# A change to a kernel

A Trainium2 kernel in raw Bass. Each change is traced through the code before it is run; then its result is given, and at the end why.

## The inputs

From the reference program:

~~~python
D_MODEL = 1024
BATCH = 1
SEQ = 256
DEPTH = 2
N_MIXERS = 2
N_GLA_LAYERS = (DEPTH + 1) // 2
N_SB_LAYERS = DEPTH // 2
D_FF = 2816
EPS = 1e-6
GLA_HEADS = 4
GLA_DK = D_MODEL // 2
GLA_DV = D_MODEL
GLA_HK = GLA_DK // GLA_HEADS
GLA_HV = GLA_DV // GLA_HEADS
GLA_GATE_RANK = 16
GLA_GATE_TAU = 16.0
GLA_CHUNK = 64
GLA_IN_COLS = GLA_DK + GLA_DK + GLA_DV + GLA_DV + GLA_GATE_RANK
SB_HEADS = 16
SB_HD = D_MODEL // SB_HEADS
SB_QBLOCK = 128
SB_IN_COLS = 3 * D_MODEL
DEPTH_2 = 1
D_MIX = D_MODEL
D_CONV = D_MIX // 2
D_ATTN = D_MIX - D_CONV
CONV_WIDTH = 3
CONV_GROUPS = 8
HEAD_DIM = 64
V_DIM = 2 * HEAD_DIM
N_HEADS = D_ATTN // V_DIM
Q_WIDTH = N_HEADS * 2 * HEAD_DIM
D_IN = 3 * D_CONV + 2 * Q_WIDTH + N_HEADS * V_DIM
Q_BLOCK = 128
N_EXPERT_GROUPS = 4
EXPERTS_PER_GROUP = 8
TOP_K = 2
D_EXPERT = D_MODEL // 2
_drawn_inputs = setup_inputs
def setup_inputs(seed=0):
    out = dict(first_inputs(seed))
    for name, value in second_inputs(seed + 1).items():
        if name != "x":
            out[name + "_2"] = value
    return out
def setup_inputs(seed=0):
    import zlib
    import numpy as np
    out = dict(_drawn_inputs(seed))
    spreads = {}
    factors = {'conv_out_g_2': 12.511,
     'q_norm_g_2': 4.094,
     'k_norm_g_2': 4.936,
     'lambda_k2_2': 3.907,
     'attn_subln_g_2': 13.408,
     'lambda_q1_2': 2.948,
     'ffn_norm_g_2': 5.352}
    for name, (base, spread) in spreads.items():
        noise = np.random.default_rng([zlib.crc32(name.encode()), seed]).standard_normal(out[name].shape)
        drawn = base * np.exp(spread * noise) if base else spread * noise
        out[name] = __import__('jax').numpy.asarray(drawn.astype(out[name].dtype))
    for name, factor in factors.items():
        out[name] = (out[name] * factor).astype(out[name].dtype)
    return out
~~~

## The kernel

This version passes the check below. Parts that the changes do not touch are left out, as marked.

~~~python
from contextlib import ExitStack
import numpy as np
import concourse.bass as bass
from concourse import mybir
F32 = mybir.dt.float32
F32R = mybir.dt.float32r
I32 = mybir.dt.int32
U32 = mybir.dt.uint32
ALU = mybir.AluOpType
ACT = mybir.ActivationFunctionType
AX = mybir.AxisListType.X
P = 128
TOKENS = 256
TT = TOKENS // P
D = 1024
KD = D // P
EPS = 1e-6
BANK = 512
# ... lines 19 to 22 left out
N_CHUNKS = D_FF // CHUNK
FFN_PIECES = 3 * N_CHUNKS
IN_CHUNKS = 6
# ... lines 26 to 30 left out
GLA_COLS = IN_CHUNKS * BANK + GLA_RANK
# ... lines 32 to 37 left out
DA_HEADS, DA_HD, DA_V = 4, 64, 128
D_CONV = 512
# ... lines 40 to 42 left out
NEG = -1e30
GROUPS, PER_GROUP, EXPERTS = 4, 8, 32
# ... lines 45 to 55 left out
FIRST_PIECE = {}
# ... lines 57 to 62 left out
def build(nc, t, out):
    ctx = ExitStack()
    with ctx:
# ... lines 66 to 85 left out
        proj = sb("proj", [P, TT, GLA_COLS])
# ... lines 87 to 93 left out
        rstd = sb("rstd", [P, TT])
# ... lines 95 to 115 left out
            def take(self, n):
                self.at += n
                assert self.at <= SCRATCH, self.at
                return scratch[:, self.at - n:self.at]
        psum = ctx.enter_context(nc.psum_tensor("psum", [P, 8, BANK], F32))
        def banks(a, n=1):
            return psum[:, a:a + n, :].rearrange("p b n -> p (b n)")
# ... lines 123 to 133 left out
        pool_step, dve_step, act_step = sem("pool_step"), sem("dve_step"), sem("act_step")
# ... lines 135 to 138 left out
        x_half, x6_ready, squares, rstd_ready, h_ready = (sem(n) for n in ("x_half", "x6_ready", "squares", "rstd_ready",
# ... lines 140 to 145 left out
        in_first, in_copied = sem("in_first"), [sem("in_copied0"), sem("in_copied1")]
        g = {n: sem("gla_" + n) for n in ("rank", "rank_sb", "rankT", "rankT_sb", "z", "z_read", "ln", "qkT", "q_sb",
                                          "k_sb", "diff", "decay", "scaled", "scores", "kept", "out", "sq", "silu", "summed", "roots")}
        s = {n: sem("sb_" + n) for n in ("consts", "qT", "kT", "q_sb", "k_sb", "z", "masked", "ln", "sp", "sums", "w")}
        m = {n: sem("mix_" + n) for n in ("cleared", "lam", "lam_exp", "sq", "sum", "root", "qk", "qkT", "qk_sb", "dots", "bias",
                                          "exp", "a", "aT", "aT_sb", "u", "shifted", "conv", "out")}
# ... lines 152 to 158 stand in the diff
        ffns = [(t[f"ffn{1 + i % 2}_w_gate"][i // 2], t[f"ffn{1 + i % 2}_w_up"][i // 2],
                 t[f"ffn{1 + i % 2}_w_down"][i // 2]) for i in range(4)]
        gain_rows = [t["mix_norm"], t["ffn2_norm"], t["attn_norm_g_2"], t["ffn_norm_g_2"]]
# ... lines 162 to 174 left out
        def piece_loads(sp, p, r, parts):
            if p >= RING or not isinstance(r, int):
                sp.wait_ge(split, p - RING + 1 + scales_with(r, 3))
            for dst, src in parts:
                sp.dma_start(dst, src).then_inc(landed_of(p, r)[0], 16)
        def round_piece(act, p, r=0):
# ... lines 181 to 183 left out
            act.activation(high[:, p % RING, :], raw_of(p), ACT.Copy).then_inc(rounded, 1)
        def split_piece(dve, p, r=0):
            dve.wait_ge(rounded, p + 1 + scales_with(r, 3))
            dve.tensor_tensor(low[:, p % RING, :], raw_of(p), high[:, p % RING, :].bitcast(F32),
                              ALU.subtract).then_inc(split, 1)
# ... lines 189 to 192 left out
        def gate_up_parts(p, w_gate, w_up, half, col):
            dst = raw_of(p).rearrange("p (k n) -> p k n", k=4)
# ... lines 195 to 197 left out
        def down_parts(p, w_down, row):
            dst = raw_of(p).rearrange("p (k n) -> p k n", k=2)
            src = w_down[bass.ds(row, 2 * P), :].rearrange("(k p) n -> p k n", p=P)
            return [(dst[:, i, :], src[:, i, :]) for i in range(2)]
        def in_parts(p, w, half, n, name):
            if name == "sb_in" and n < SB_QK_CHUNKS:
                dst = raw_of(p).rearrange("p (k n) -> p k n", k=4)
# ... lines 205 to 207 left out
            dst = raw_of(p).rearrange("p (k n) -> p k n", k=4)
# ... lines 209 to 266 left out
        def root_act(act, k, tt=1):
# ... lines 268 to 270 left out
        def rstd_dve(dve, k, tt=1):
# ... lines 272 to 274 left out
        def have_rstd(eng, k, tt=1):
            eng.wait_ge(rstd_ready, root_no(k, tt) + 1)
# ... lines 277 to 279 left out
        def normed_x(dve, k, tt):
            dve.wait_ge(gain_loaded, 32)
            have_rstd(dve, k, tt)
            wait_x(dve, k, tt, 1)
            to = x if k == 6 else h
            dve.scalar_tensor_tensor(to[:, tt, :], x[:, tt, :], rstd[:, tt:tt + 1], gain[:, 0 if k == 6 else 1, :], ALU.mult,
                                     ALU.mult).then_inc(x6_ready if k == 6 else h_ready, 1)
# ... lines 287 to 415 left out
        def down_tile(pe, p, tt, start=False):
# ... lines 417 to 426 left out
        AS = N_CHUNKS + 1
# ... lines 428 to 561 left out
        IN_ORDER = ["gla_in", "sb_in", "mix_in"]
# ... lines 563 to 911 left out
        OUT_BANK = [7, 4, 5, 6]
# ... lines 913 to 928 left out
        def sb_pe(pe):
# ... lines 930 to 963 left out
            def outs(j):
                pe.wait_ge(s["w"], SB_UNITS if j else 2)
                for c in in_copied:
                    pe.wait_ge(c, done + (5 if j < 2 else 6))
                dst = banks(OUT_BANK[j])
                for i in range(2):
                    u = 2 * j + i
                    w = by_head(sw[u])
                    for late in range(2):
                        for a in range(UNIT):
                            v = proj[:, late, SB_V + (UNIT * u + a) * SB_HD:SB_V + (UNIT * u + a + 1) * SB_HD]
                            at = i * TOKENS
                            to = dst[a * SB_HD:(a + 1) * SB_HD, at + late * P:at + TOKENS]
                            src = w[:, a, TOKENS:HEAD_COLS] if late else w[:, a, 0:TOKENS]
                            ins = pe.matmul(to, v, src, start=i == 0 and not late, stop=bool(late), skip_group_check=True)
                ins.then_inc(turned, 1)
# ... lines 980 to 1001 left out
        def sb_act(act, step):
            b, done = FIRST_PIECE["sb_in"], IN_CHUNKS * IN_ORDER.index("sb_in")
# ... lines 1004 to 1017 left out
            for n in range(IN_CHUNKS):
# ... lines 1019 to 1029 left out
                act.activation(proj[:, 0, n * BANK:(n + 1) * BANK], banks((2 * n) % 3), ACT.Copy,
                               scale=rstd[:, 0:1]).then_inc(in_copied[0], 1)
# ... lines 1032 to 1039 left out
        def sb_dve(dve, step):
            b, done = FIRST_PIECE["sb_in"], IN_CHUNKS * IN_ORDER.index("sb_in")
# ... lines 1042 to 1082 left out
        HEAD = 3 * P
        mexp = [area.take(2 * HEAD) for _ in range(2)]
        ma = [area.take(HEAD) for _ in range(2)]
        maT = [area.take(HEAD) for _ in range(DA_HEADS)]
        shifted = [area.take(TT * D_CONV) for _ in range(2)]
        conv_w = area.take(CONV_W * D_CONV)
        conv_gain = area.take(D_CONV)
        params = levels[:, :, :].rearrange("p a n -> p (a n)")
        sub_gain, lam_in = params[:, 128:256], params[:, 256:512]
        XC, BG, CG, QK, VV = 0, D_CONV, 2 * D_CONV, 3 * D_CONV, 5 * D_CONV
# ... lines 1093 to 1103 left out
        def both(off, n):
            return proj[:, :, off:off + n]
        def by_tile(v):
            return v.rearrange("p (a n) -> p a n", a=TT)
        def dot_banks(hd):
            return 3 + 2 * (hd % 2)
        CONV_BANK, ATTN_BANK = [4, 6], [5, 7]
        def mix_pe(pe):
            done = IN_CHUNKS * IN_ORDER.index("mix_in")
# ... lines 1113 to 1115 left out
            def dots(hd):
# ... lines 1117 to 1120 left out
                for c in range(2):
                    rows, dst = slice(DA_HD * c, DA_HD * (c + 1)), banks(dot_banks(hd) + c)
                    pe.matmul(dst[:, 0:P], mqT[rows, at:at + P], mkT[rows, at:at + P], start=True, stop=False,
                              skip_group_check=True)
                for c in range(2):
                    rows, dst = slice(DA_HD * c, DA_HD * (c + 1)), banks(dot_banks(hd) + c)
# ... lines 1127 to 1155 left out
                    turn_a(3)
            def turn_half(tt, j):
                dst = banks((ATTN_BANK if j else CONV_BANK)[tt])
# ... lines 1159 to 1185 stand in the diff
                products(0, 1)
                products(1, 0)
                for tt in range(TT):
                    pe.wait_ge(h_ready, H_AT["mix"] + 2 + tt)
# ... lines 1190 to 1193 left out
        def mix_act(act, step):
            b, done = FIRST_PIECE["mix_in"], IN_CHUNKS * IN_ORDER.index("mix_in")
            def copies(n):
                act.wait_ge(in_first, done + n + 1)
                act.activation(proj[:, 0, columns("mix_in", n)], banks((2 * n) % 3), ACT.Copy,
                               scale=rstd[:, 0:1]).then_inc(in_copied[0], 1)
                act.wait_ge(used, b + 2 * n + 2)
                act.activation(proj[:, 1, columns("mix_in", n)], banks((2 * n + 1) % 3), ACT.Copy,
                               scale=rstd[:, 1:2]).then_inc(in_copied[1], 1)
            def qk_root(i):
                for c in in_copied:
                    act.wait_ge(c, done + i + 1)
                if i:
                    act.wait_ge(m["sum"], i)
                act.activation(by_tile(square[:, :]), both(QK + i * D_CONV, D_CONV), ACT.Square).then_inc(m["sq"], 1)
# ... lines 1209 to 1211 left out
            def turned_qk(i):
# ... lines 1213 to 1215 left out
                act.activation((mqT, mkT)[i], banks(3 + 2 * i, 2), ACT.Copy, scale=(q_gain, k_gain)[i]).then_inc(m["qk_sb"], 1)
# ... lines 1217 to 1226 left out
            def turned_a(hd):
                act.wait_ge(m["aT"], hd + 1)
                act.activation(maT[hd], TURN_X[:, 0:HEAD], ACT.Copy).then_inc(m["aT_sb"], 1)
            def piece(i):
                round_piece(act, b + i)
            def conv_root_act():
                act.wait_ge(m["conv"], 1)
                act.activation(both(XC, D_CONV), both(CG, D_CONV), ACT.Square).then_inc(m["sq"], 1)
                act.wait_ge(m["sum"], 3)
                act.activation(conv_root, conv_sum, ACT.Sqrt, scale=8.0 / D_CONV, bias=eps[:, :]).then_inc(m["root"], 1)
            def high_half(tt, j, number):
                act.wait_ge(turned, 4 * MIX_TURN + number)
                act.activation(turn_bank(hT_high, tt, j), banks((ATTN_BANK if j else CONV_BANK)[tt]).rearrange(
                    "p (k n) -> p k n", n=P), ACT.Copy).then_inc(turn_high, 1)
# ... lines 1241 to 1255 left out
            act.activation(lam[:, 2:4], lam[:, 0:2], ACT.Exp).then_inc(m["lam_exp"], 1)
# ... lines 1257 to 1265 left out
            piece(11)
            copies(4)
            piece(12)
# ... lines 1269 to 1276 stand in the diff
            for tt in range(TT):
                act.wait_ge(m["out"], tt + 1)
                act.activation(square[:, tt * D_CONV:(tt + 1) * D_CONV], banks(ATTN_BANK[tt]), ACT.Square).then_inc(m["sq"], 1)
                act.wait_ge(m["sum"], tt + 4)
                act.activation(out_stat(tt, "root"), out_stat(tt, "sum"), ACT.Sqrt, scale=1.0 / DA_V,
# ... lines 1282 to 1286 left out
        def mix_dve(dve, step):
            b, done = FIRST_PIECE["mix_in"], IN_CHUNKS * IN_ORDER.index("mix_in")
            def piece(i):
                split_piece(dve, b + i)
            def prepare():
# ... lines 1292 to 1295 left out
                dve.tensor_reduce(lam[:, 0:2], lam_in[:, 0:128].rearrange("p (a n) -> p a n", n=DA_HD), AX,
                                  ALU.add).then_inc(m["lam"], 1)
            def qk_norm(i):
                dve.wait_ge(m["sq"], i + 1)
                sums = stat[:, 16 * i:16 * i + 16]
                dve.tensor_reduce(sums, square[:, :].rearrange("p (a n) -> p a n", n=DA_HD), AX, ALU.add).then_inc(m["sum"], 1)
# ... lines 1302 to 1307 left out
            def scores(hd):
                bank = dot_banks(hd)
                top = head_stat(hd, "top")
# ... lines 1311 to 1315 left out
                dve.tensor_scalar(head_stat(hd, "bias"), top, -1.0, None, ALU.mult).then_inc(m["bias"], 1)
            def weights(hd):
# ... lines 1318 to 1324 left out
                parts = ((0, 0, P), (1, P, HEAD))
# ... lines 1326 to 1329 left out
                for tt, lo, hi in parts:
                    second = mexp[hd % 2][:, HEAD + lo:HEAD + hi]
                    ins = dve.scalar_tensor_tensor(ma[hd % 2][:, lo:hi], mexp[hd % 2][:, lo:hi], inverse[:, 2 * tt:2 * tt + 1],
                                                   second, ALU.mult, ALU.add)
# ... lines 1334 to 1342 stand in the diff
                step(dve.tensor_tensor(by_tile(shifted[1]), by_tile(shifted[1]), weight(0), ALU.mult))
                step(dve.tensor_tensor(acc, acc, by_tile(shifted[0]), ALU.add))
                step(dve.tensor_tensor(acc, acc, by_tile(shifted[1]), ALU.add))
                for c in in_copied:
# ... lines 1347 to 1362 stand in the diff
                    "p (k n) -> p k n", n=P), turn_bank(hT_high, tt, j).bitcast(F32), ALU.subtract).then_inc(turn_low, 1)
            piece(2)
            prepare()
            piece(3)
            piece(4)
# ... lines 1368 to 1380 left out
            for c in in_copied:
                dve.wait_ge(c, done + 4)
            scores(2)
            dve.tensor_tensor(both(XC, D_CONV), both(XC, D_CONV), both(CG, D_CONV), ALU.mult).then_inc(m["u"], 1)
            piece(10)
            scores(3)
# ... lines 1387 to 1400 stand in the diff
                                  square[:, tt * D_CONV:(tt + 1) * D_CONV].rearrange("p (a n) -> p a n", n=DA_V), AX,
                                  ALU.add).then_inc(m["sum"], 1)
                dve.wait_ge(m["root"], tt + 4)
                step(dve.reciprocal(out_stat(tt, "inverse"), out_stat(tt, "root")))
                for hd in range(DA_HEADS):
# ... lines 1406 to 1409 left out
                ins.then_inc(h_ready, 1)
# ... lines 1411 to 1414 left out
        def mix_pool(pool, step):
            pool.wait_ge(x_half, half_no(5, 1, 1) + 1)
            pool.memset(shifted[0][0:1, 0:D_CONV], 0.0)
            pool.memset(shifted[1][0:2, 0:D_CONV], 0.0).then_inc(m["cleared"], 1)
# ... lines 1419 to 1421 left out
            for dst, src in loads:
                pool.dma_start(dst, src.partition_broadcast(P)).then_inc(mix_loaded, 16)
# ... lines 1424 to 1427 left out
        def mix_conv_pool(pool, step):
            pool.wait_ge(m["u"], 1)
            for rows in (slice(0, EVEN_ROWS), slice(EVEN_ROWS, P)):
                for i in range(2):
                    n = i + 1
                    stop = min(rows.stop, P - n)
                    pool.dma_start(by_tile(shifted[i])[rows.start + n:stop + n, :, :],
                                   both(XC, D_CONV)[rows.start:stop, :, :]).then_inc(m["shifted"], 16)
            for i in range(2):
                n = i + 1
                for r in range(n):
                    pool.dma_start(shifted[i][r:r + 1, D_CONV:2 * D_CONV],
                                   proj[P - n + r:P - n + r + 1, 0, XC:XC + D_CONV]).then_inc(m["shifted"], 16)
        pa = route_tables[:, :]
        taken = [0]
        def take(n, dt=F32):
            taken[0] += n
            assert taken[0] <= 2 * KD * TOKENS
            v = pa[:, taken[0] - n:taken[0]]
# ... lines 1447 to 1457 stand in the diff
        counts, tiles_of = take(3 * EXPERTS), take(3 * EXPERTS)
        count, rank = counts[:, 0:EXPERTS], counts[:, EXPERTS:]
        over, tile_no = tiles_of[:, 0:EXPERTS], tiles_of[:, EXPERTS:]
        over_to, over_from, tile_base = take(EXPERTS), take(EXPERTS), take(EXPERTS)
        place_in, item = take(TT * EXPERTS), take(TT * EXPERTS)
        chosen = take(2 * TT * EXPERTS)
        item_of, place_of = take(2 * TT), take(2 * TT)
        from_slot, first_slot, too_far = take(2 * TT), take(2 * TT), take(2 * TT)
# ... lines 1466 to 1472 stand in the diff
        batch_x = area.take(KD * P).rearrange("p (k n) -> p k n", n=P)
        batch_y = area.take(D)
        spread = area.take(TOKENS)
        item_gate, item_act, item_aT = area.take(P), area.take(P), area.take(P)
        ROUTE = banks(0)
        CNT = 2 * TT * (GROUPS + EXPERTS)
        experts = [t[f"w_exp_{n}_2"].rearrange("o g e k n -> (o g e) k n") for n in ("gate", "up", "down")]
        BATCH_X = banks(0, 2)
        SPREAD_Y = [banks(2, 2), banks(4, 2)]
        ITEM_GU, ITEM_AT = banks(6)[:, 0:2 * P], banks(6)[:, 2 * P:3 * P]
        ITEM_Y, SPREAD = banks(7)[:, 0:2 * P], banks(7)[:, 2 * P:4 * P]
        QUARTER = D // TILES
        PER_BATCH = 3 * TILES
        def k_of(v, k):
            return v[:, k * TT:(k + 1) * TT]
# ... lines 1488 to 1551 stand in the diff
            step(dve.tensor_scalar(share[:, 0:TT], gap_exp, 1.0, None, ALU.add))
            step(dve.reciprocal(share[:, 0:TT], share[:, 0:TT]))
# ... lines 1554 to 1569 stand in the diff
            step(dve.tensor_scalar(over, over, 0.0, None, ALU.max))
            step(dve.tensor_tensor_scan(over_to, ones[:, 0:EXPERTS], over, 0.0, ALU.mult, ALU.add))
            step(dve.tensor_tensor(over_from, over_to, over, ALU.subtract))
            dve.scalar_tensor_tensor(place_in, tile_no, -float(SLOTS), rank, ALU.mult, ALU.add)
            step(dve.tensor_tensor(tile_base, over_from, iota[:, 0:EXPERTS], ALU.subtract))
# ... lines 1575 to 1596 left out
            for i in range(extra):
                ins = dve.tensor_scalar(batch_over[:, i:i + 1], over_to[:, EXPERTS - 1:EXPERTS], TILES * i + 0.5, None, ALU.is_gt)
            step(ins)
            step(dve.tensor_reduce(plan_f[:, 0:1], batch_over[:, 0:extra], AX, ALU.add))
            step(dve.tensor_scalar(plan_f[:, 0:1], plan_f[:, 0:1], BASE_BATCHES - 1.0, None, ALU.add))
            dve.tensor_copy(plan, plan_f).then_inc(e["plan"], 1)
# ... lines 1603 to 1625 stand in the diff
                for k in range(4 * half, 4 * half + 4):
                    tok = slice(tt * P, (tt + 1) * P)
                    pe.matmul(ROUTE[:, tt * 2 * n:(tt + 1) * 2 * n], hT_high[:, k, tok],
                              router_parts[:, k, :, :].rearrange("p i n -> p (i n)"), start=tt == 0 and k == 0, stop=False,
                              skip_group_check=True)
                    ins = pe.matmul(ROUTE[:, tt * 2 * n:tt * 2 * n + n], hT_low[:, k, tok], router_high[:, k, :],
                                    start=False, stop=False, skip_group_check=True)
                if half == 1 and tt == 1:
                    ins.then_inc(e["logits"], 1)
            first_products(pe, 8, products)
            pe.wait_ge(e["picked"], 1)
            a = [takes_any[:, tt * EXPERTS:(tt + 1) * EXPERTS] for tt in range(TT)]
            for c, terms in enumerate((((ones[:, 0:P], a[0]), (ones[:, 0:P], a[1])), ((strict[:, :], a[0]),),
                                       ((ones[:, 0:P], a[0]), (strict[:, :], a[1])))):
                for i, (lhs, rhs) in enumerate(terms):
                    ins = pe.matmul(ROUTE[:, CNT + c * EXPERTS:CNT + (c + 1) * EXPERTS], lhs, rhs, start=c == 0 and i == 0,
                                    stop=i == len(terms) - 1, skip_group_check=True)
            ins.then_inc(e["ranks"], 1)
        def last_batch(eng):
            eng.wait_ge(e["plan"], 1)
            return eng.value_load(plan[0:1, 0:1], min_val=BASE_BATCHES - 1, max_val=MAX_BATCHES - 1)
# ... lines 1647 to 1658 left out
        def at(b, per, k):
            return b * per + k if isinstance(b, int) else b[0] * per + (b[1] * per + k)
        def pair_parts(i, b, expert):
            if i % 3 == 2:
                dst = pair(i, b).rearrange("p (c n) -> p c n", n=D)
# ... lines 1664 to 1666 left out
            dst = pair(i, b).rearrange("p (w n) -> p w n", w=2)
            return [(dst[:, j, :], experts[j][expert].rearrange("(p k) n -> p k n", k=KD)[:, rows, :].rearrange(
                "p k n -> p (k n)")) for j in range(2)]
        def pair_load(sp, i, b, expert):
            for dst, src in pair_parts(i, b, expert):
                sp.dma_start(dst, src).then_inc(landed_on(i, b), 16)
        def moe_sp(sp):
            sp.wait_ge(h_ready, H_AT["n8"])
# ... lines 1675 to 1707 left out
        def moe_pe(pe):
            route_pe(pe)
            def turn_batch(b):
                pe.wait_ge(e["picks"], at(b, 1, 1))
                for k in range(KD):
                    for tt in range(TT):
                        ins = pe.matmul(BATCH_X[:, k * P:(k + 1) * P],
# ... lines 1715 to 1728 stand in the diff
                        kk = 4 * half + k
                        for c in range(TILES):
                            out_rows = ITEM_GU[c * SLOTS:(c + 1) * SLOTS, :].rearrange("p (w n) -> p w n", w=2)
                            ins = pe.matmul(out_rows, batch_x[:, kk, j * SLOTS:(j + 1) * SLOTS],
                                            w[:, :, k, c * P:(c + 1) * P], start=kk == 0, stop=kk == KD - 1,
                                            skip_group_check=True)
# ... lines 1735 to 1738 left out
            def down(j, b):
# ... lines 1740 to 1746 left out
                for c in range(TILES):
                    for q in range(TILES):
                        ins = pe.matmul(ITEM_Y[q * SLOTS:(q + 1) * SLOTS, :], item_aT[:, c * SLOTS:(c + 1) * SLOTS],
                                        w[:, c, q * QUARTER:(q + 1) * QUARTER], start=c == 0, stop=c == TILES - 1,
                                        skip_group_check=True)
                ins.then_inc(pair_used, 1)
            def scatter(b):
# ... lines 1754 to 1756 left out
                for tt in range(TT):
                    for c in range(2):
                        ins = pe.matmul(SPREAD_Y[tt][:, c * BANK:(c + 1) * BANK], spread[:, tt * P:(tt + 1) * P],
# ... lines 1760 to 1768 stand in the diff
                    down(j, b)
                    if j == 2:
# ... lines 1771 to 1793 stand in the diff
            def result(j, b):
                act.wait_ge(pair_used, b * PER_BATCH + (3 * j + 3))
                for q in range(2):
                    ins = act.activation(batch_y[j * SLOTS:(j + 1) * SLOTS, q * QUARTER:(q + 1) * QUARTER],
                                         ITEM_Y[q * SLOTS:(q + 1) * SLOTS, :], ACT.Copy)
# ... lines 1799 to 1807 left out
        def moe_dve(dve, step):
# ... lines 1809 to 1825 left out
            with dve.Fori(0, n + 1) as b:
# ... lines 1827 to 1831 left out
                for tt in range(TT):
                    dve.wait_ge(e["scattered"], b * TT + (tt + 1))
                    dve.tensor_tensor(x[:, tt, :], SPREAD_Y[tt], x[:, tt, :], ALU.add).then_inc(e["added"], 1)
# ... lines 1835 to 1837 left out
        def _(sp):
# ... lines 1839 to 1852 left out
            for tt in range(TT):
                sp.wait_ge(e["added"], n * TT + (tt + 1))
# ... lines 1855 to 1857 left out
        def _(pool):
            n_steps = [0]
            def step(ins):
                n_steps[0] += 1
                ins.then_inc(pool_step, 1)
                pool.wait_ge(pool_step, n_steps[0])
# ... lines 1864 to 1877 left out
            for dst, src in ((router[:, :, 0:GROUPS], t["w_router_group_2"]), (router[:, :, GROUPS:], t["w_router_expert_2"])):
                pool.dma_start(dst, src[0].rearrange("(k p) n -> p k n", p=P)).then_inc(small_loaded, 16)
# ... lines 1880 to 1904 left out
            def step(ins):
                n_steps[0] += 1
                ins.then_inc(act_step, 1)
                act.wait_ge(act_step, n_steps[0])
# ... lines 1909 to 1939 left out
            def step(ins):
                n_steps[0] += 1
                ins.then_inc(dve_step, 1)
                dve.wait_ge(dve_step, n_steps[0])
# ... lines 1944 to 2006 left out
~~~

## The check

Each version is built for the chip and then run in the instruction-level simulator with its race detector on. The run must end, and the outputs must be finite and agree with the reference within bounds. A version can fail by a data race, a semaphore race, a deadlock, NaN or inf, wrong values, a read of memory that it has not written, or a refusal by the build. The simulator fills memory that was never written with NaN and refuses most reads of bytes that still belong to an earlier tile.

## Change 1, to the kernel above

~~~diff
--- before.py
+++ after.py
@@ -152,7 +152,7 @@
         e = {n: sem("moe_" + n) for n in ("logits", "gexp_in", "gexp", "picked", "ranks", "slots", "plan", "tables",
                                           "pick_parts", "picks", "x_turned", "x_sb", "gate_up", "silu", "act", "a_turned",
                                           "a_sb", "down", "y_act", "y_dve", "shares_turned", "shares_sb", "scattered",
-                                          "added")}
+                                          "added", "counted", "shares")}
         stored_out = sem("stored_out")
         w_in = {"gla_in": t["gla_w_in"][0], "sb_in": t["sb_w_in"][0], "mix_in": t["w_in_2"][0]}
         w_out = {"gla_out": t["gla_w_out"][0], "sb_out": t["sb_w_out"][0], "mix_out": t["w_out_2"][0]}
@@ -1159,27 +1159,26 @@
                 for i in range(4):
                     ins = pe.transpose(dst[:, i * P:(i + 1) * P], h[:, tt, (4 * j + i) * P:(4 * j + i + 1) * P], ident[:, :])
                 ins.then_inc(turned, 1)
-            def outs():
-                for c in in_copied:
-                    pe.wait_ge(c, done + IN_CHUNKS)
+            def outs(tt):
+                pe.wait_ge(in_copied[tt], done + IN_CHUNKS)
                 pe.wait_ge(m["aT_sb"], DA_HEADS)
-                for tt in range(TT):
-                    dst = banks(ATTN_BANK[tt])
-                    for hd in range(DA_HEADS):
-                        a, col = maT[hd], slice(hd * DA_V, (hd + 1) * DA_V)
-                        v0, v1 = (proj[:, i, VV + hd * DA_V:VV + (hd + 1) * DA_V] for i in range(TT))
-                        if tt == 0:
-                            ins = pe.matmul(dst[:, col], a[:, 0:P], v0, start=hd == 0, stop=True, skip_group_check=True)
-                        else:
-                            pe.matmul(dst[:, col], a[:, P:2 * P], v0, start=hd == 0, stop=False, skip_group_check=True)
-                            ins = pe.matmul(dst[:, col], a[:, 2 * P:], v1, start=False, stop=True, skip_group_check=True)
-                    ins.then_inc(m["out"], 1)
+                dst = banks(ATTN_BANK[tt])
+                for hd in range(DA_HEADS):
+                    a, col = maT[hd], slice(hd * DA_V, (hd + 1) * DA_V)
+                    v0, v1 = (proj[:, i, VV + hd * DA_V:VV + (hd + 1) * DA_V] for i in range(TT))
+                    if tt == 0:
+                        ins = pe.matmul(dst[:, col], a[:, 0:P], v0, start=hd == 0, stop=True, skip_group_check=True)
+                    else:
+                        pe.matmul(dst[:, col], a[:, P:2 * P], v0, start=hd == 0, stop=False, skip_group_check=True)
+                        ins = pe.matmul(dst[:, col], a[:, 2 * P:], v1, start=False, stop=True, skip_group_check=True)
+                ins.then_inc(m["out"], 1)
             in_quarters(pe, "mix_in", 7, after)
             def front(products):
+                outs(0)
+                outs(1)
                 pe.wait_ge(h_ready, H_AT["mix"] + 1)
                 for tt in range(TT):
                     turn_half(tt, 0)
-                outs()
                 pe.wait_ge(turn_low, 4 * MIX_TURN + 1)
                 products(0, 0)
                 pe.wait_ge(turn_low, 4 * MIX_TURN + 2)
@@ -1269,8 +1268,8 @@
             turned_a(2)
             turned_a(3)
             piece(13)
+            copies(5)
             conv_root_act()
-            copies(5)
             act.wait_ge(used, b + IN_PIECES)
             for tt in range(TT):
                 high_half(tt, 0, tt + 1)
@@ -1334,9 +1333,11 @@
                 ins.then_inc(m["a"], 1)
             def weight(i):
                 return conv_w[:, i * D_CONV:(i + 1) * D_CONV].rearrange("p (o n) -> p o n", o=1).to_broadcast([P, TT, D_CONV])
+            acc = both(CG, D_CONV)
+            def conv_unshifted():
+                dve.wait_ge(m["u"], 1)
+                dve.tensor_tensor(acc, both(XC, D_CONV), weight(2), ALU.mult)
             def conv():
-                acc = both(CG, D_CONV)
-                dve.tensor_tensor(acc, both(XC, D_CONV), weight(2), ALU.mult)
                 dve.wait_ge(m["shifted"], 7 * 16)
                 dve.wait_ge(m["cleared"], 1)
                 dve.tensor_tensor(by_tile(shifted[0]), by_tile(shifted[0]), weight(1), ALU.mult)
@@ -1347,16 +1348,18 @@
                     dve.wait_ge(c, done + 5)
                 dve.tensor_tensor(acc, acc, both(BG, D_CONV), ALU.mult).then_inc(m["conv"], 1)
             def conv_norm():
+                hc = h[:, :, 0:D_CONV]
+                dve.wait_ge(m["conv"], 1)
+                g_row = conv_gain.rearrange("p (o n) -> p o n", o=1).to_broadcast([P, TT, D_CONV])
+                dve.tensor_tensor(hc, acc, g_row, ALU.mult)
                 dve.wait_ge(m["sq"], 3)
                 dve.tensor_reduce(conv_sum, both(XC, D_CONV).rearrange("p a (b n) -> p a b n", n=D_CONV // 8), AX,
                                   ALU.add).then_inc(m["sum"], 1)
                 dve.wait_ge(m["root"], 3)
                 step(dve.reciprocal(conv_sum, conv_root))
-                v = both(CG, D_CONV).rearrange("p a (b n) -> p a b n", n=D_CONV // 8)
+                v = hc.rearrange("p a (b n) -> p a b n", n=D_CONV // 8)
                 r = conv_sum.rearrange("p (a b o) -> p a b o", a=TT, o=1).to_broadcast([P, TT, 8, D_CONV // 8])
-                step(dve.tensor_tensor(v, v, r, ALU.mult))
-                g_row = conv_gain.rearrange("p (o n) -> p o n", o=1).to_broadcast([P, TT, D_CONV])
-                dve.tensor_tensor(h[:, :, 0:D_CONV], both(CG, D_CONV), g_row, ALU.mult).then_inc(h_ready, 1)
+                dve.tensor_tensor(v, v, r, ALU.mult).then_inc(h_ready, 1)
             def low_half(tt, j, number):
                 dve.wait_ge(turn_high, 4 * MIX_TURN + number)
                 dve.tensor_tensor(turn_bank(hT_low, tt, j), banks((ATTN_BANK if j else CONV_BANK)[tt]).rearrange(
@@ -1387,14 +1390,14 @@
             weights(2)
             weights(3)
             piece(11)
+            conv_unshifted()
             piece(12)
-            dve.wait_ge(m["u"], 1)
             conv()
-            piece(13)
             conv_norm()
             dve.wait_ge(used, b + IN_PIECES)
             for tt in range(TT):
                 low_half(tt, 0, tt + 1)
+            piece(13)
             for tt in range(TT):
                 dve.wait_ge(m["sq"], tt + 4)
                 dve.tensor_reduce(out_stat(tt, "sum"),
@@ -1447,11 +1450,11 @@
             return v if dt is F32 else v.bitcast(dt)
         early = levels[:, :, :].rearrange("p a n -> p (a n)")
         iota, group_pad = early[:, 0:P], early[:, P:P + TT * 8]
-        logits, logits_low = take(TT * (GROUPS + EXPERTS)), take(TT * (GROUPS + EXPERTS))
+        logits = take(TT * (GROUPS + EXPERTS))
         group_top, group_at = take(TT * 8), take(TT * 8, U32)
-        group, group_off = take(TT), take(TT)
+        group, group_other = take(TT), take(TT * GROUPS)
         group_exp, group_gate = take(TT * GROUPS), take(TT)
-        group_hot, group_pick, mine = take(TT * GROUPS), take(TT * EXPERTS), take(TT * PER_GROUP)
+        mine = take(TT * EXPERTS)
         top, top_at, pick = take(TT * 8), take(TT * 8, U32), take(TT * 2)
         gap, gap_exp, share = take(TT), take(TT), take(2 * TT)
         takes, takes_any = take(2 * TT * EXPERTS), take(TT * EXPERTS)
@@ -1466,7 +1469,7 @@
         over_expert, over_test = take(MAX_OVER * EXPERTS), take(MAX_OVER * EXPERTS)
         batch_over = take(4)
         plan_f, plan = take(1 + ITEMS), take(1 + ITEMS, I32)
-        first_hot, second_share = take(TT * P), take(TT * P)
+        hots, weighed = take(2 * TT * P), take(2 * TT * P)
         picks, shares = take(TT * P), take(TT * P)
         area = Area()
         area.take(PAIRS * PAIR - 3 * RING * SLOT)
@@ -1488,64 +1491,52 @@
         def route_dve(dve, step):
             dve.wait_ge(e["tables"], 1)
             dve.memset(group_pad, -3e38)
-            for tt in range(TT):
-                normed_x(dve, 8, tt)
+            normed_x(dve, 8, 0)
             dve.wait_ge(e["logits"], 1)
             dve.memset(plan_f, 0.0)
             n = GROUPS + EXPERTS
             parts = ROUTE[:, 0:CNT].rearrange("p (a i n) -> p a i n", a=TT, i=2)
-            step(dve.tensor_copy(by_tile(logits_low), parts[:, :, 1, :]))
-            have_rstd(dve, 8)
-            for tt in range(TT):
-                c = slice(tt * n, (tt + 1) * n)
-                ins = dve.tensor_tensor(logits[:, c], parts[:, tt, 0, :], logits_low[:, c], ALU.add)
-            step(ins)
-            for tt in range(TT):
-                c = slice(tt * n, (tt + 1) * n)
-                ins = dve.tensor_scalar(logits[:, c], logits[:, c], rstd[:, tt:tt + 1], None, ALU.mult)
-            step(ins)
             lg = by_tile(logits)
-            step(dve.tensor_copy(by_tile(group_pad)[:, :, 0:GROUPS], lg[:, :, 0:GROUPS]))
+            step(dve.tensor_copy(lg, parts[:, :, 1, :]))
+            step(dve.tensor_tensor(by_tile(group_pad)[:, :, 0:GROUPS], parts[:, :, 0, 0:GROUPS], lg[:, :, 0:GROUPS], ALU.add))
             for tt in range(TT):
                 c = slice(8 * tt, 8 * tt + 8)
                 step(dve.max(group_top[:, c], group_pad[:, c]))
                 ins = dve.max_index(group_at[:, c], group_top[:, c], group_pad[:, c])
             step(ins)
             highest = by_tile(group_top)[:, :, 0:1]
-            dve.tensor_tensor(by_tile(group_exp), lg[:, :, 0:GROUPS], highest.to_broadcast([P, TT, GROUPS]),
-                              ALU.subtract).then_inc(e["gexp_in"], 1)
             step(dve.tensor_copy(group, by_tile(group_at)[:, :, 0]))
-            dve.tensor_scalar(group_off, group, float(PER_GROUP), None, ALU.mult)
-            for tt in range(TT):
-                ins = dve.tensor_scalar(group_hot[:, GROUPS * tt:GROUPS * (tt + 1)], iota[:, 0:GROUPS], group[:, tt:tt + 1],
-                                        None, ALU.is_equal)
+            dve.tensor_tensor(lg[:, :, GROUPS:], parts[:, :, 0, GROUPS:], lg[:, :, GROUPS:], ALU.add)
+            for tt in range(TT):
+                ins = dve.tensor_scalar(group_other[:, GROUPS * tt:GROUPS * (tt + 1)], iota[:, 0:GROUPS], group[:, tt:tt + 1],
+                                        NEG, ALU.not_equal, ALU.mult)
             step(ins)
             for tt in range(TT):
-                hot = group_hot[:, GROUPS * tt:GROUPS * (tt + 1)].rearrange("p (g o) -> p g o", o=1)
-                ins = dve.tensor_tensor(group_pick[:, EXPERTS * tt:EXPERTS * (tt + 1)].rearrange("p (g e) -> p g e", g=GROUPS),
+                other = group_other[:, GROUPS * tt:GROUPS * (tt + 1)].rearrange("p (g o) -> p g o", o=1)
+                ins = dve.tensor_tensor(mine[:, EXPERTS * tt:EXPERTS * (tt + 1)].rearrange("p (g e) -> p g e", g=GROUPS),
                                         lg[:, tt, GROUPS:].rearrange("p (g e) -> p g e", g=GROUPS),
-                                        hot.to_broadcast([P, GROUPS, PER_GROUP]), ALU.mult)
+                                        other.to_broadcast([P, GROUPS, PER_GROUP]), ALU.add)
             step(ins)
-            step(dve.tensor_reduce(by_tile(mine), group_pick.rearrange("p (a g e) -> p a e g", a=TT, g=GROUPS), AX, ALU.add))
             for tt in range(TT):
                 c = slice(8 * tt, 8 * tt + 8)
-                step(dve.max(top[:, c], mine[:, c]))
-                ins = dve.max_index(top_at[:, c], top[:, c], mine[:, c])
+                v = mine[:, EXPERTS * tt:EXPERTS * (tt + 1)]
+                step(dve.max(top[:, c], v))
+                ins = dve.max_index(top_at[:, c], top[:, c], v)
             step(ins)
             step(dve.tensor_copy(pick.rearrange("p (k a) -> p a k", k=2), by_tile(top_at)[:, :, 0:2]))
-            dve.tensor_tensor(gap, by_tile(top)[:, :, 1], by_tile(top)[:, :, 0], ALU.subtract).then_inc(e["gexp_in"], 1)
-            for k in range(2):
-                ins = dve.tensor_tensor(k_of(pick, k), k_of(pick, k), group_off, ALU.add)
-            step(ins)
-            for k in range(2):
-                for tt in range(TT):
-                    q = k * TT + tt
-                    ins = dve.tensor_scalar(takes[:, q * EXPERTS:(q + 1) * EXPERTS], iota[:, 0:EXPERTS], pick[:, q:q + 1], None,
-                                            ALU.is_equal)
-            step(ins)
+            def of_choices(v, n):
+                return v.rearrange("p (q o) -> p q o", o=1).to_broadcast([P, 2 * TT, n])
+            def for_choices(v, n):
+                return v.rearrange("p (o n) -> p o n", o=1).to_broadcast([P, 2 * TT, n])
+            step(dve.tensor_tensor(takes.rearrange("p (q n) -> p q n", n=EXPERTS), for_choices(iota[:, 0:EXPERTS], EXPERTS),
+                                   of_choices(pick, EXPERTS), ALU.is_equal))
             half = TT * EXPERTS
             dve.tensor_tensor(takes_any, takes[:, 0:half], takes[:, half:], ALU.add).then_inc(e["picked"], 1)
+            dve.tensor_tensor(by_tile(group_exp), by_tile(group_pad)[:, :, 0:GROUPS],
+                              highest.to_broadcast([P, TT, GROUPS]), ALU.subtract).then_inc(e["gexp_in"], 1)
+            dve.tensor_tensor(gap, by_tile(top)[:, :, 1], by_tile(top)[:, :, 0], ALU.subtract).then_inc(e["gexp_in"], 1)
             dve.tensor_scalar(first_slot, pick, float(SLOTS), None, ALU.mult)
+            normed_x(dve, 8, 1)
             dve.wait_ge(e["gexp"], 2)
             step(dve.tensor_reduce(group_gate, by_tile(group_exp), AX, ALU.add))
             dve.reciprocal(group_gate, group_gate)
@@ -1554,16 +1545,16 @@
             step(dve.tensor_tensor(share[:, 0:TT], share[:, 0:TT], group_gate, ALU.mult))
             step(dve.tensor_tensor(share[:, TT:], share[:, 0:TT], gap_exp, ALU.mult))
             dve.wait_ge(e["ranks"], 1)
-            step(dve.tensor_copy(counts, ROUTE[:, CNT:CNT + 3 * EXPERTS]))
             def at_choice(table, to):
                 step(dve.tensor_tensor(chosen.rearrange("p (k n) -> p k n", k=2), takes.rearrange("p (k n) -> p k n", k=2),
                                        table.rearrange("p (o n) -> p o n", o=1).to_broadcast([P, 2, half]), ALU.mult))
                 step(dve.tensor_reduce(to, chosen.rearrange("p (q n) -> p q n", n=EXPERTS), AX, ALU.add))
-            at_choice(rank, place_of)
+            at_choice(ROUTE[:, CNT + EXPERTS:CNT + 3 * EXPERTS], place_of)
             dve.tensor_tensor(first_slot, first_slot, place_of, ALU.add)
             step(dve.tensor_scalar(too_far, place_of, SLOTS - 0.5, float(P * SLOTS), ALU.is_gt, ALU.mult))
             step(dve.tensor_tensor(from_slot, first_slot, too_far, ALU.add))
             picks_of(dve, 0)
+            dve.wait_ge(e["counted"], 1)
             step(dve.tensor_scalar(count, count, -1.0, None, ALU.add))
             step(dve.tensor_scalar(tiles_of, counts, 1.0 / SLOTS, (1.0 - SLOTS) / (2 * SLOTS), ALU.mult, ALU.add))
             step(dve.tensor_scalar(tiles_of, tiles_of, TO_NEAREST, TO_NEAREST, ALU.add, ALU.subtract))
@@ -1603,23 +1594,21 @@
         def picks_of(dve, i):
             if not isinstance(i, int):
                 dve.tensor_scalar(from_slot, from_slot, -float(P), None, ALU.add).then_inc(e["pick_parts"], 1)
-                dve.wait_ge(e["pick_parts"], i * 2)
-                dve.wait_ge(e["x_turned"], i)
+                dve.wait_ge(e["pick_parts"], i * 3)
+                dve.wait_ge(e["x_turned"], i * 2)
+            def four(v):
+                return v.rearrange("p (q n) -> p q n", n=P)
+            def each(v):
+                return v.rearrange("p (q o) -> p q o", o=1).to_broadcast([P, 2 * TT, P])
+            dve.tensor_tensor(four(hots), iota.rearrange("p (o n) -> p o n", o=1).to_broadcast([P, 2 * TT, P]), each(from_slot),
+                              ALU.is_equal).then_inc(e["pick_parts"], 1)
+            dve.wait_ge(e["pick_parts"], i * 3 + 1)
+            dve.tensor_tensor(picks, hots[:, 0:TT * P], hots[:, TT * P:], ALU.add).then_inc(e["picks"], 1)
+            dve.tensor_tensor(four(weighed), four(hots), each(share), ALU.mult).then_inc(e["pick_parts"], 1)
+            dve.wait_ge(e["pick_parts"], i * 3 + 2)
+            if not isinstance(i, int):
                 dve.wait_ge(e["shares_turned"], i)
-            for tt in range(TT):
-                c = slice(tt * P, (tt + 1) * P)
-                dve.tensor_scalar(first_hot[:, c], iota, from_slot[:, tt:tt + 1], None, ALU.is_equal)
-                ins = dve.tensor_scalar(second_share[:, c], iota, from_slot[:, TT + tt:TT + tt + 1],
-                                        share[:, TT + tt:TT + tt + 1], ALU.is_equal, ALU.mult)
-            ins.then_inc(e["pick_parts"], 1)
-            dve.wait_ge(e["pick_parts"], i * 2 + 1)
-            for tt in range(TT):
-                c = slice(tt * P, (tt + 1) * P)
-                dve.scalar_tensor_tensor(picks[:, c], iota, from_slot[:, TT + tt:TT + tt + 1], first_hot[:, c],
-                                         ALU.is_equal, ALU.add)
-                ins = dve.scalar_tensor_tensor(shares[:, c], first_hot[:, c], share[:, tt:tt + 1], second_share[:, c],
-                                               ALU.mult, ALU.add)
-            ins.then_inc(e["picks"], 1)
+            dve.tensor_tensor(shares, weighed[:, 0:TT * P], weighed[:, TT * P:], ALU.add).then_inc(e["shares"], 1)
         def route_pe(pe):
             n = GROUPS + EXPERTS
             def products(half, tt):
@@ -1715,14 +1704,18 @@
                                         h[:, tt, :].rearrange("p (n k) -> p k n", k=KD)[:, k, :],
                                         picks[:, tt * P:(tt + 1) * P], start=tt == 0, stop=tt == TT - 1,
                                         skip_group_check=True)
-                ins.then_inc(e["x_turned"], 1)
-            def turn_shares():
+                    if k % 4 == 3:
+                        ins.then_inc(e["x_turned"], 1)
+            def turn_shares(b):
+                pe.wait_ge(e["shares"], at(b, 1, 1))
                 for tt in range(TT):
                     ins = pe.transpose(SPREAD[:, tt * P:(tt + 1) * P], shares[:, tt * P:(tt + 1) * P], ident[:, :])
                 ins.then_inc(e["shares_turned"], 1)
             def gate_up(j, b):
                 for half in range(2):
                     i = 3 * j + half
+                    if j == 0:
+                        pe.wait_ge(e["x_sb"], at(b, 2, half + 1))
                     pair_there(pe, i, b)
                     w = pair(i, b).rearrange("p (w k n) -> p w k n", w=2, k=4)
                     for k in range(4):
@@ -1760,9 +1753,10 @@
                                         batch_y[:, c * BANK:(c + 1) * BANK], start=True, stop=True, skip_group_check=True)
                     ins.then_inc(e["scattered"], 1)
             def batch(b, following):
-                pe.wait_ge(e["x_sb"], at(b, 1, 1))
                 for j in range(TILES):
                     gate_up(j, b)
+                    if isinstance(b, int) and j == 0:
+                        turn_shares(b)
                     if j == 1:
                         turn_batch(following)
                     turn_inner(j, b)
@@ -1771,23 +1765,33 @@
                         pe.wait_ge(e["y_act"], at(b, TILES, 3))
                         pe.wait_ge(e["y_dve"], at(b, TILES, 3))
                         pe.wait_ge(e["shares_sb"], at(b, 1, 1))
-                        turn_shares()
+                        turn_shares(following)
                 scatter(b)
             pe.wait_ge(h_ready, H_AT["n8"] + TT)
+            pe.wait_ge(e["counted"], 1)
             turn_batch(0)
-            turn_shares()
             batch(0, 1)
             n = last_batch(pe)
             with pe.Fori(0, n) as c:
                 batch((c, 1), (c, 2))
         def moe_act(act):
+            have_rstd(act, 8)
             act.wait_ge(e["gexp_in"], 1)
-            act.activation(group_exp, group_exp, ACT.Exp).then_inc(e["gexp"], 1)
+            for tt in range(TT):
+                c = slice(GROUPS * tt, GROUPS * (tt + 1))
+                ins = act.activation(group_exp[:, c], group_exp[:, c], ACT.Exp, scale=rstd[:, tt:tt + 1])
+            ins.then_inc(e["gexp"], 1)
             act.wait_ge(e["gexp_in"], 2)
-            act.activation(gap_exp, gap, ACT.Exp).then_inc(e["gexp"], 1)
+            for tt in range(TT):
+                ins = act.activation(gap_exp[:, tt:tt + 1], gap[:, tt:tt + 1], ACT.Exp, scale=rstd[:, tt:tt + 1])
+            ins.then_inc(e["gexp"], 1)
+            act.wait_ge(e["ranks"], 1)
+            act.activation(counts, ROUTE[:, CNT:CNT + 3 * EXPERTS], ACT.Copy).then_inc(e["counted"], 1)
             def rows(i):
-                act.wait_ge(e["x_turned"], i + 1)
-                act.activation(batch_x.rearrange("p k n -> p (k n)"), BATCH_X, ACT.Copy).then_inc(e["x_sb"], 1)
+                for half in range(2):
+                    c = slice(half * BANK, (half + 1) * BANK)
+                    act.wait_ge(e["x_turned"], i * 2 + (half + 1))
+                    act.activation(batch_x.rearrange("p k n -> p (k n)")[:, c], BATCH_X[:, c], ACT.Copy).then_inc(e["x_sb"], 1)
             def silu(j, b):
                 act.wait_ge(pair_used, b * PER_BATCH + (3 * j + 2))
                 act.activation(item_gate, ITEM_GU[:, 0:P], ACT.Silu).then_inc(e["silu"], 1)
~~~

### Trace

1. The hunks, in order.
- Semaphores `moe_counted` and `moe_shares` are added.
- `mix_pe`: `outs` becomes `outs(tt)`, with one `in_copied[tt]` wait each. Both calls move ahead of the `h_ready` wait and `turn_half(tt, 0)`. Banks 5 and 7.
- `mix_act`: `copies(5)` moves before `conv_root_act()`.
- `mix_dve`: `conv_unshifted` is split off. `conv_norm` multiplies by the gain first, into `h[:, :, 0:512]`. `piece(13)` moves after the low halves.
- Tables: `logits_low`, `group_off`, `group_hot` and `group_pick` go; `group_other` comes; `mine` grows to 64; `hots` and `weighed` are 512 each.
- `route_dve`: logits stay unscaled, a mask is added instead of multiplied, `normed_x(8, 1)` comes later, and ranks are read from PSUM.
- `picks_of`: three `pick_parts` per batch, plus `shares`.
- `moe_pe`: two `x_turned` per batch, and `turn_shares(b)` waits on `shares`.
- `moe_act`: scaled exponentials, a copy of the counts, and `rows` in halves.

2. Mix `outs`. Could banks 5 and 7 still have a reader once the `h_ready` wait is no longer in front? Dots of head 3 use `3 + 2 * (3 % 2)` = banks 5 and 6. They feed the weights, then `aT`, then `maT[3]`. `pe.wait_ge(m["aT_sb"], DA_HEADS)` needs the fourth `turned_a`, so those reads and the read of `TURN_X` are over. V: `outs(0)` waits for `in_copied[0]` = done+6. `outs(1)` uses v0 and v1; PE passed the wait for tile 0 earlier and now waits for tile 1. Every V byte it reads is covered.

3. Does `copies(5)` ahead of the conv root make a cycle? It waits for `in_first` done+6 and `used` b+12, that is, input pieces 0 to 11. The Vector queue issues `piece(11)` before either conv part, and PE runs `in_quarters` before `front`. `conv()` needs done+5 only, given by `copies(4)` earlier. Nothing points back. Chunk 5 is outside the XC, BG and CG columns, since conv is allowed to run at done+5.

4. `piece(13)` late: the low halves wait for `turn_high` and `used` b+`IN_PIECES`. The first high halves follow `turned`, which comes from `turn_half(tt, 0)`, placed in front of every output product. No low half in front of `piece(13)` depends on piece 13, so PE may wait for it harmlessly.

5. Conv data. `conv_unshifted` waits for `u` and writes `acc` over CG after the multiply that read CG. The next reader of `acc` is behind `step(... shifted[1] ... weight(0))`. In `conv_norm`, `dve.wait_ge(m["conv"], 1)` covers the read of `acc`. The ACT `Square` reads CG and writes XC, while Vector only reads CG: no overlap. Is `h` still being read? Conv completion needs five chunks copied, hence the projection's transposes done; scores and weights of all heads are earlier too. `hc` is then read by `v * r` behind the stepped reciprocal. Scaling by r after the gain gives the same product, and `h_ready` still rises once.

6. Table space. Float words: logits 72, group top/at 32, group/other 10, exp/gate 10, mine 64, top/at/pick 36, gap and share 8, takes 192, counts and tiles 192, over 96, place/item 128, chosen 128, small ones 20; total 988. The end adds 4 + 1024 + 512 = 1540 plus the plan. `MAX_OVER` and `ITEMS` are in left-out lines; growth is 422 words under an assert at 2\*8\*256 = 4096. With 512 choices in 32-slot tiles, an overflow near 16 would give 1024 more and leave the sum below 4096.

7. Routing values. `parts[:, :, 1, :]` is copied to `lg` with a step, then added to part 0: one PSUM input each, as the Trainium skill's PSUM page demands. Dropping a positive `rstd` keeps order. The mask is `(iota != group) * -1e30`, so the own group adds zero and `max_index` over 32 gives the global expert number; `group_off` is not needed. The exponentials restore the factor by `scale=rstd[:, tt:tt + 1]` on differences, after `have_rstd(act, 8)`. The padding of `group_pad` stays out of `group_exp`, because the slice is `0:GROUPS`. `takes` order q = k\*TT+tt matches `pick` "p (k a)".

8. Does delaying `normed_x(8, 1)` strand anyone? PE reads `h` only after `H_AT["n8"] + TT`, behind `route_pe`, whose `picked` precedes that instruction. ACT increments `gexp` without needing h. No cycle.

9. Bank 0 after `ranks`. ACT reads `ROUTE[:, CNT:CNT + 3 * EXPERTS]`, while Vector reads the last 64 columns in `at_choice`. Both waits are only `ranks` >= 1, so the reads can overlap on one bank and the same quadrants. The bytes are only read, hence no memory hazard. The Trainium skill's PSUM page says that overlapping ScalarE and VectorE reads of one bank and quadrant collide on the chip. Whether the simulator's detector counts read against read is not printed. This stays an open risk. PE's next write there waits for `counted` and, in `turn_batch`, for `picks`, which follows the stepped `at_choice`. `count` in SBUF is first read after `dve.wait_ge(e["counted"], 1)`.

10. `picks_of` counts. i=0: hots 1, wait 1; weighed 2, wait 2. i=1: shift makes 3, wait 3; hots 4, wait 4; weighed 5, wait 5. i=2: 6, wait 6. `x_turned` >= 2i means `turn_batch(i-1)` ended before `picks` is overwritten; `shares_turned` >= i protects `shares`. `hots` half 0 plus half 1 is choice 0 plus choice 1 for both tiles, and `weighed` is the same with share q.

11. PE batch. k=3 and k=7 increment `x_turned`, exactly at the bank 0 and bank 1 boundary. ACT half 0 reads bank 0 while PE fills bank 1. `gate_up(0, b)` waits for `x_sb` 2b+1 and 2b+2; batch (c, 1) gives 2c+3 and 2c+4. `turn_batch(following)` at j=1 is behind both waits, so BATCH_X is free.

12. `turn_shares(0)` now follows `gate_up(0, 0)`. Vector's `picks_of` for batch 1 waits for `shares_turned` >= 1, after giving `picks`. PE reaches that transpose needing only `rows(0)` and weight loads, so the wait is met. At j=2, `turn_shares(following)` wants `shares` = b+2, from i=b+1. `Fori(0, n + 1)` has n+1 trips, enough if each makes one batch of picks. The copy into `spread` is in left-out lines. A copy placed between `rows(0)` and the first silu would fit; one ahead of `rows(0)` would hang, and nothing printed puts it there.

13. Weighing. Values, counts and buffer reuse close wherever the lines are printed. The riskiest new access is the pair of reads of bank 0 after `ranks`. Its data are sound, and the later overwrite is held by `pe.wait_ge(e["counted"], 1)`. What remains is whether a read pair is reported as a bank conflict; the place of the `spread` copy is a smaller doubt. The forecast is a pass, with a data-race report as the main alternative.

Verdict before the run: it passes the check (chance of passing: 75 in 100).

### Result

The version failed with a data race.

~~~text
PsumBankConflict: PSUM bank conflict (core 0): DVE READ(psum) and the earlier Activation READ(psum) both use PSUM bank 0, partitions 0-31, and nothing orders them: the earlier instruction is Activation instruction #624 and engine DVE is only synchronized with Activation instructions through #623.
Prior Instruction I-1784 : ACT Activation wait:S[moe_ranks]>=1 out=[dt.float32@route_tables_50_set+424:[[4096, 128], [1, 96]]] in=[dt.float32@psum_set+144:[[4096, 128], [1, 96]], 0, 1, 0] func=ActivationFunctionType.Copy  update:S[moe_counted]++1
Current Instruction I-2918 : DVE TensorTensor wait:S[moe_ranks]>=1 out=[dt.float32@route_tables_50_set+840:[[4096, 128], [1, 128]]] in=[dt.float32@route_tables_50_set+232:[[4096, 128], [1, 128]], dt.float32@psum_set+176:[[4096, 128], [0, 2], [1, 64]]] op=AluOpType.mult  update:S[dve_step]++1
~~~

## Trying a fix

Step 9 of the trace names this: ACT I-1784 (#624, `moe_counted`) and Vector I-2918 both read bank 0 after `moe_ranks` alone. The ACT copy must follow Vector's read; `pick_parts` 1, raised behind the stepped `at_choice`, supplies that without delaying the picks.

~~~diff
--- before.py
+++ after.py
@@ -1787,4 +1787,5 @@
             ins.then_inc(e["gexp"], 1)
             act.wait_ge(e["ranks"], 1)
+            act.wait_ge(e["pick_parts"], 1)
             act.activation(counts, ROUTE[:, CNT:CNT + 3 * EXPERTS], ACT.Copy).then_inc(e["counted"], 1)
             def rows(i):
~~~

Vector's stepped read of the ranks is complete before `hots` raises `pick_parts`, so the ACT copy starts after it. The second increment follows Vector's own wait for the first, so no semaphore race. Vector waits for `counted` only after `picks_of(dve, 0)`, and ACT has given both `gexp` counts before, so no cycle. What remains is a fault hidden later, likeliest around the `spread` copy in left-out lines; a pass is favoured. Chance of passing: 82 in 100.

The patched version passed the check.

The run confirms that the added wait orders the two bank 0 readers; the patched version was not run on a chip. The fault is cured, and the ACT copy is kept but gives up its overlap with Vector's rank read. "The ACT copy must follow Vector's read" is too strong: either order serves. By the printed lines, moving `dve.wait_ge(e["counted"], 1)` ahead of `at_choice` would order the two reads as well; that was not run. `pick_parts` rises somewhat later than that read ends.

## Why change 1 failed

The Trainium skill's PSUM page gives the rule: ScalarE and VectorE may not access one bank and quadrant at the same time, even when both only read. Before the change Vector alone read these columns, through `step(dve.tensor_copy(counts, ROUTE[:, CNT:CNT + 3 * EXPERTS]))`.

A chip can meet the same fault whenever the two reads overlap in time. The same page measured overlapping reads of this kind raising `PSUM_COLLISION`, with the colliding readers mostly getting wrong data. This kernel on a chip: not run.

The trace in hindsight. Step 9 found the exact pair and then went wrong: "The bytes are only read, hence no memory hazard." The page it cited says that colliding reads mostly return wrong data, and that PSUM is to be guarded by bank and quadrant rather than by address. Leaving read against read as an open doubt about the checker was therefore too weak; the result shows that the check reports it as a data race.

Step 13 repeated the slip with "Its data are sound" and leaned on `pe.wait_ge(e["counted"], 1)`, which orders PE's later write and not the two readers. The printed code put Vector's own `counted` wait behind `picks_of(dve, 0)`, too late for its read of the ranks. Step 13's smaller doubt, the place of the `spread` copy, caused no failure in the run of the patched version.

The space count of step 6 agrees with the message's offsets: `takes` at 232, `counts` at 424, `chosen` at 840.

To carry over. Whenever two engines access one PSUM bank and quadrant, check that a semaphore orders the two accesses, whichever bytes they touch and even if both only read. A wait that protects the bank from a later TensorE write does not by itself order the readers.
